# A change to a kernel

A Trainium2 kernel in Tile. Each change is traced through the code before it is run; then its result is given, and at the end why.

## The reference

~~~python
import numpy as np
def setup_inputs():
    batch, seq, heads, dim = (16, 512, 16, 64)
    return {'x': np.random.randn(batch, seq, heads, dim).astype(np.float32), 'cos': np.random.randn(seq, dim // 2).astype(np.float32), 'sin': np.random.randn(seq, dim // 2).astype(np.float32)}
def reference(x: np.ndarray, cos: np.ndarray, sin: np.ndarray) -> np.ndarray:
    batch, seq, heads, dim = x.shape
    half_dim = dim // 2
    x1, x2 = (x[..., :half_dim].copy(), x[..., half_dim:].copy())
    cos = cos[None, :, None, :].copy()
    sin = sin[None, :, None, :].copy()
    rotated_first = x1[..., :half_dim // 2] * cos[..., :half_dim // 2] - x1[..., half_dim // 2:] * sin[..., :half_dim // 2]
    rotated_second = x1[..., :half_dim // 2] * sin[..., :half_dim // 2] + x1[..., half_dim // 2:] * cos[..., :half_dim // 2]
    return np.concatenate([rotated_first, rotated_second, x2], axis=-1).astype(np.float32)
import numpy as _np_drawn
_drawn = setup_inputs
def setup_inputs():
    _np_drawn.random.seed(70126179)
    return _drawn()
~~~

## The kernel

This version passes the check below.

~~~python
from contextlib import ExitStack
import concourse.bass as bass
import concourse.tile as tile
from concourse import bass_utils, mybir
from concourse._compat import with_exitstack
@with_exitstack
def kernel_body(
    ctx: ExitStack,
    tc: tile.TileContext,
    x: bass.AP,
    cos: bass.AP,
    sin: bass.AP,
    out: bass.AP,
):
    nc = tc.nc
    fp32 = mybir.dt.float32
    P = 128
    B, S, H, D = x.shape
    Q = D // 4
    HF = D // 2
    K = 16
    T = B * S // (P * K)
    PB = S // K
    REP = P // PB
    R = H * D
    NS = 3
    KC = K // 2
    K0 = K // 4
    xf = x.rearrange("b s h d -> (b s h d)").rearrange("(t p f) -> t p f", t=T, p=P)
    of = out.rearrange("b s h d -> (b s h d)").rearrange("(t p f) -> t p f", t=T, p=P)
    cosf = cos.rearrange("(p k) j -> p (k j)", k=K)
    sinf = sin.rearrange("(p k) j -> p (k j)", k=K)
    const_pool = ctx.enter_context(tc.tile_pool(name="const", bufs=1))
    b_pool = ctx.enter_context(tc.tile_pool(name="bp", bufs=1, space=bass.MemoryType.PSUM))
    ring = const_pool.tile([P, NS, K, H, D], fp32)
    stage = const_pool.tile([PB, 2, K, HF], fp32)
    table = const_pool.tile([P, 2, K, 2, Q], fp32)
    def rows(t, lo, hi):
        return ring[:, t % NS, lo:hi].rearrange("p k h d -> p (k h d)")
    def load(t, lo=0, hi=K):
        nc.sync.dma_start(out=rows(t, lo, hi), in_=xf[t, :, lo * R : hi * R])
    def store(t, lo=0, hi=K):
        nc.sync.dma_start(out=of[t, :, lo * R : hi * R], in_=rows(t, lo, hi))
    nc.gpsimd.dma_start(out=stage[:, 0].rearrange("p k j -> p (k j)"), in_=cosf)
    nc.gpsimd.dma_start(out=stage[:, 1].rearrange("p k j -> p (k j)"), in_=sinf)
    load(0, 0, K0)
    load(0, K0, K)
    load(1)
    load(2, 0, KC)
    for r in range(REP):
        nc.vector.tensor_copy(
            out=table[r * PB : (r + 1) * PB].rearrange("p t k c j -> p (t k) c j"),
            in_=stage.rearrange("p t k j -> p (t k) j")[:, :, 0:Q]
            .unsqueeze(2)
            .to_broadcast((PB, 2 * K, 2, Q)),
        )
    C = table[:, 0].rearrange("p k c j -> p k (c j)")
    Sn = table[:, 1].rearrange("p k c j -> p k (c j)")
    def rotate(t, lo, hi):
        n = hi - lo
        x1 = ring[:, t % NS, lo:hi, :, 0:HF]
        c = C[:, lo:hi].unsqueeze(2).to_broadcast((P, n, H, HF))
        s = Sn[:, lo:hi].unsqueeze(2).to_broadcast((P, n, H, HF))
        b_full = b_pool.tile([P, KC, H, HF], fp32, name="b_t")
        b_t = b_full[:, 0:n]
        nc.vector.tensor_mul(out=b_t, in0=x1, in1=s)
        nc.vector.tensor_mul(out=x1, in0=x1, in1=c)
        nc.vector.tensor_sub(
            out=x1[:, :, :, 0:Q], in0=x1[:, :, :, 0:Q], in1=b_t[:, :, :, Q:HF]
        )
        nc.vector.tensor_add(
            out=x1[:, :, :, Q:HF], in0=x1[:, :, :, Q:HF], in1=b_t[:, :, :, 0:Q]
        )
    rotate(0, 0, K0)
    rotate(0, K0, (K0 + K) // 2)
    rotate(0, (K0 + K) // 2, K)
    store(0)
    load(2, KC, K)
    load(3)
    for t in range(1, T):
        rotate(t, 0, KC)
        rotate(t, KC, K)
        store(t)
_INS = ['x', 'cos', 'sin']
_OUTS = [((16, 512, 16, 64), 'float32')]
def kernel(**inputs):
    import numpy as _np
    import concourse.bacc as _bacc
    import concourse.tile as _tile
    from concourse import mybir as _mybir
    from concourse.bass_utils import run_bass_kernel_spmd as _run
    nc = _bacc.Bacc("TRN2", target_bir_lowering=False, num_devices=1)
    arrays, args = {}, []
    for name in _INS:
        a = _np.ascontiguousarray(inputs[name])
        if a.dtype.kind in "iu":
            a = a.astype(_np.int64)
        arrays[f"in_{name}_dram"] = a
        args.append(nc.dram_tensor(f"in_{name}_dram", a.shape, _mybir.dt.from_np(a.dtype), kind="ExternalInput").ap())
    for i, (shape, dtype) in enumerate(_OUTS):
        dt = _mybir.dt.from_np(_np.dtype(dtype))
        args.append(nc.dram_tensor(f"out_{i}_dram", shape, dt, kind="ExternalOutput").ap())
    with _tile.TileContext(nc) as tc:
        kernel_body(tc, *args)
    r = _run(nc, [arrays], core_ids=[0])
    got = tuple(r.results[0][f"out_{i}_dram"] for i in range(len(_OUTS)))
    return got[0]
~~~

## The check

Each version is built for the chip and then run in the instruction-level simulator with its race detector on. The run must end, and the outputs must be finite and agree with the reference within bounds. A version can fail by a data race, a semaphore race, a deadlock, NaN or inf, wrong values, a read of memory that it has not written, or a refusal by the build. The simulator fills memory that was never written with NaN and refuses most reads of bytes that still belong to an earlier tile. Tile gives a tile its slot at its first write; tiles of one tag take their slots in the order in which the code first writes them, while other ready work may be reordered; a deadlock over slots is found when the kernel is built.

## Change 1, to the kernel above

~~~diff
--- before.py
+++ after.py
@@ -26,34 +26,36 @@
     NS = 3
     KC = K // 2
     K0 = K // 4
-    xf = x.rearrange("b s h d -> (b s h d)").rearrange("(t p f) -> t p f", t=T, p=P)
-    of = out.rearrange("b s h d -> (b s h d)").rearrange("(t p f) -> t p f", t=T, p=P)
+    xf = x.rearrange("(t b) (j k) h d -> t j b (k h d)", t=T, k=K)
+    of = out.rearrange("(t b) (j k) h d -> t j b (k h d)", t=T, k=K)
     cosf = cos.rearrange("(p k) j -> p (k j)", k=K)
     sinf = sin.rearrange("(p k) j -> p (k j)", k=K)
     const_pool = ctx.enter_context(tc.tile_pool(name="const", bufs=1))
     b_pool = ctx.enter_context(tc.tile_pool(name="bp", bufs=1, space=bass.MemoryType.PSUM))
     ring = const_pool.tile([P, NS, K, H, D], fp32)
-    stage = const_pool.tile([PB, 2, K, HF], fp32)
+    stage = const_pool.tile([P, 2, K, HF], fp32)
     table = const_pool.tile([P, 2, K, 2, Q], fp32)
     def rows(t, lo, hi):
         return ring[:, t % NS, lo:hi].rearrange("p k h d -> p (k h d)")
     def load(t, lo=0, hi=K):
-        nc.sync.dma_start(out=rows(t, lo, hi), in_=xf[t, :, lo * R : hi * R])
+        nc.sync.dma_start(out=rows(t, lo, hi), in_=xf[t, :, :, lo * R : hi * R])
     def store(t, lo=0, hi=K):
-        nc.sync.dma_start(out=of[t, :, lo * R : hi * R], in_=rows(t, lo, hi))
-    nc.gpsimd.dma_start(out=stage[:, 0].rearrange("p k j -> p (k j)"), in_=cosf)
-    nc.gpsimd.dma_start(out=stage[:, 1].rearrange("p k j -> p (k j)"), in_=sinf)
+        nc.sync.dma_start(out=of[t, :, :, lo * R : hi * R], in_=rows(t, lo, hi))
+    nc.vector.memset(stage[:, :, :, 0:Q], 0.0)
+    first = stage.rearrange("(j b) t k i -> j b t (k i)", b=REP)
+    nc.gpsimd.dma_start(out=first[:, 0, 0], in_=cosf)
+    nc.gpsimd.dma_start(out=first[:, 0, 1], in_=sinf)
     load(0, 0, K0)
     load(0, K0, K)
     load(1)
     load(2, 0, KC)
-    for r in range(REP):
-        nc.vector.tensor_copy(
-            out=table[r * PB : (r + 1) * PB].rearrange("p t k c j -> p (t k) c j"),
-            in_=stage.rearrange("p t k j -> p (t k) j")[:, :, 0:Q]
-            .unsqueeze(2)
-            .to_broadcast((PB, 2 * K, 2, Q)),
-        )
+    nc.vector.stream_shuffle(
+        out=table.rearrange("p t k c j -> p (t k) c j"),
+        in_=stage.rearrange("p t k j -> p (t k) j")[:, :, 0:Q]
+        .unsqueeze(2)
+        .to_broadcast((P, 2 * K, 2, Q)),
+        mask=[p // REP * REP for p in range(32)],
+    )
     C = table[:, 0].rearrange("p k c j -> p k (c j)")
     Sn = table[:, 1].rearrange("p k c j -> p k (c j)")
     def rotate(t, lo, hi):
~~~

### Trace

1. The diff, hunk by hunk.
- `xf`, `of`: the DRAM views become `t j b (k h d)`, shape [4, 32, 4, 16384]. This alters the mapping of partitions to batch and sequence.
- `stage`: grows from [32, 2, 16, 32] to [128, 2, 16, 32] fp32.
- `load`, `store`: the DRAM side gets one more dim; `rows` is unchanged, [128, n·1024].
- New `nc.vector.memset(stage[:, :, :, 0:Q], 0.0)`.
- New view `first`; the two GpSimd DMAs write `first[:, 0, 0]` and `first[:, 0, 1]`.
- The four `tensor_copy` calls give way to one `stream_shuffle` over 128 partitions with a 32-entry mask.
- No pool tag, PSUM tile or explicit semaphore is touched.

2. Constants. B=16, S=512, H=16, D=64, Q=16, HF=32, K=16. T = 8192/2048 = 4, PB = 32, REP = 4, R = 1024, KC = 8, K0 = 4.

3. The new DRAM mapping. `(t b)` with t=4 gives b=4, and `(j k)` with k=16 gives j=32. `xf[t]` is [32, 4, 16384], walked j first, then b. Against the 128 rows of `rows`, partition p = 4j + b holds batch 4t + b, sequence positions 16j..16j+15.
- t=0, p=0: batch 0, s 0..15.
- t=0, p=5: batch 1, s 16..31.
- t=3, p=127: batch 15, s 496..511.
Before the change, p held j = p % 32. Now it holds j = p // 4, so the table on partition p has to carry row p // 4 of `cosf`.

4. Do load and store agree? `of` uses the same pattern and the same slice. `load(0, 0, K0)` moves 32·4·4096 elements into 128·4096, and the counts match. `(k h d)` is contiguous in DRAM (strides 1024, 64, 1), so a full row is 16384·4 = 65536 bytes, as before. The DRAM side is 3-D and the SBUF side 2-D; whether the builder pairs unequal ranks depends on lines that are not printed. The slowest dims, 32 and 128, are both divisible by 16. All 64 (t, b)·(j) blocks per batch group are covered once: 4·4 batches by 32 sequence blocks.

5. Space. `stage` takes 2·16·32·4 = 4096 bytes per partition in both versions, since the allocation reserves its bytes on all 128 partitions. `ring` is 196608 and `table` 4096, total 204800, unchanged and about 8 KiB below 208 KiB.

6. The cos and sin DMAs. `first[:, 0, 0]` is [32, 512]: dim 0 steps four partitions, and partition 4j receives `cosf[j]` at t=0, all 512 elements. `first[:, 0, 1]` puts `sinf[j]` at t=1 on the same partitions. Is a partition step of 4 legal here? The Trainium skill, "SBUF — State Buffer", demands a step of exactly one row in dim 0 for compute engines and refers DMAs to their own rule. The Trainium skill, "DMA: Bandwidth & Descriptors", warns of a non-leading dim that steps whole partitions. After the index `0` on b, the only partition step lies in dim 0, and the later dim is 512 contiguous elements inside the 1024-element row. The warned form is not present. Both sides are fp32, with no cast.

7. Order of memset and DMAs. The memset writes columns 0:16 of every (t, k) on all 128 partitions. The DMAs then overwrite partitions 0, 4, …, 124. Could the zeros land after the cos values? Both write the tile `stage`, the memset comes first in the code, and Tile tracks write-after-write through the tile's access history, so each DMA waits on the memset. The two DMAs write bytes 0..2047 and 2048..4095 of a row, which are disjoint.

8. Does the shuffle read unwritten bytes? Its input is `[:, :, 0:Q]` of the `p (t k) j` view, on all 128 partitions. The memset covers exactly that set: every t, every k, columns 0:16. Columns 16:32 on partitions not divisible by 4 stay unwritten, and no line reads them. The broadcast dim has step 0 and adds no bytes. The read is closed by the memset line.

9. Does the mask deliver row p // 4? The mask is [0,0,0,0,4,4,4,4,…,28,28,28,28]. The shuffle is a 32-way permute; read as output lane i taking input lane mask[i] in each group of 32 partitions:
- p=0..3 take partition 0, `cosf[0]`; needed 0.
- p=5 takes partition 4, `cosf[1]`; needed 5 // 4 = 1.
- p=70 = 64 + 6 takes 64 + 4 = 68, `cosf[17]`; needed 17.
- p=127 = 96 + 31 takes 124, `cosf[31]`; needed 31.
No source leaves its group of 32, so the routing limits between quadrants are not met. Every source is a partition the DMAs filled, so no zero reaches `table`. The builder's definition of `mask` is not printed; a mask with repeats only makes sense in this gather reading.

10. Operands of the shuffle. Input and output are SBUF fp32, both start at partition 0 and have shape [128, 32, 2, 16], with dim 0 stepping one row. There are three free dims, as in the removed copies. The instruction has one tensor input, so the hang for two inputs in different quadrants cannot arise. Whether `stream_shuffle` accepts a step-0 dim the Trainium skill does not say. The output names all 1024 elements of each `table` row once, and both halves c=0,1 get `cos[s, 0:16]`, which is what `rotate` needs for columns 0:16 and 16:32.

11. Neighbours on VectorE and removed waits. The order is memset, shuffle, then `tensor_mul(out=b_t, in0=x1, in1=s)`. The removed copies carried waits on the two DMAs and fed `C` and `Sn`. The shuffle reads `stage` and writes `table` under the same tile names, so Tile derives the same read-after-write edges. The chain memset, DMAs, shuffle has no cycle: the memset waits on nothing.

12. The ring. Tiles 0, 1, 2 use slots 0, 1, 2, and tile 3 uses slot 0. `load(3)` follows `store(0)` in the code, a write after a read of `ring`. `load(2, KC, K)` precedes `rotate(2, …)`. Rotation sizes are 4, 6, 6, then 8, 8, all within KC = 8. In DRAM the four stores write batches 0-3, 4-7, 8-11 and 12-15, which are disjoint bytes. Columns 32:64 pass through untouched.

13. Weighing. No fault was followed to a failure. The riskiest new access is the shuffle's read of all 128 partitions of `stage`, closed by `nc.vector.memset(stage[:, :, :, 0:Q], 0.0)`, with the values closed by `mask=[p // REP * REP for p in range(32)]`. What remains open is the builder's acceptance of the unequal-rank DMAs, the DMA destination with a partition step of 4 and the broadcast input of the shuffle; any of these would show as a refusal at build. The printed lines show no rule broken, so the forecast is a pass.

Verdict before the run: it passes the check (chance of passing: 66 in 100).

### Result

The version passed the check. It also gave the right result on a Trainium2 chip.

## Why change 1 passed

A near version read memory that it had not written, or went out of bounds:

~~~text
RuntimeError: Attempt to read data for sbuf tensor stage_62 (id: 7) accessed memory that's partially uninitialized
~~~

From that version to this one:

~~~diff
--- before.py
+++ after.py
@@ -42,4 +42,5 @@
     def store(t, lo=0, hi=K):
         nc.sync.dma_start(out=of[t, :, :, lo * R : hi * R], in_=rows(t, lo, hi))
+    nc.vector.memset(stage[:, :, :, 0:Q], 0.0)
     first = stage.rearrange("(j b) t k i -> j b t (k i)", b=REP)
     nc.gpsimd.dma_start(out=first[:, 0, 0], in_=cosf)
~~~

The change moves sequence block j from the partitions with p % 32 = j to those with p // 4 = j, so the `cos` and `sin` DMAs now write `first[:, 0, 0]` and `first[:, 0, 1]`, which lie on partitions 0, 4, …, 124 only: 32 of 128. The `stream_shuffle` names `stage.rearrange("p t k j -> p (t k) j")[:, :, 0:Q]` as its input, all 128 partitions. On the other 96 partitions the only writer of those bytes is `nc.vector.memset(stage[:, :, :, 0:Q], 0.0)`, which covers exactly the columns read.

The near version lacks that one line and stopped with "sbuf tensor stage_62 (id: 7) accessed memory that's partially uninitialized". The message names the tensor, not the instruction; the shuffle is the only reader of `stage`. The rule comes from the message read against the code: the whole input access pattern must be written, even where `mask=[p // REP * REP for p in range(32)]` selects only filled partitions. The earlier kernel needed no memset because its `stage` had 32 partitions and the two DMAs filled it completely.

The zeros do not reach `table`: the DMAs follow the memset on the same tile, and the mask takes partitions divisible by 4. The near version on a chip: not run; its values would likely not depend on the unselected partitions.

The trace in hindsight. Step 8 decided it: it matched the shuffle's 128-partition read to the memset's extent. One count in step 4 is false: "All 64 (t, b)·(j) blocks per batch group"; a value of t has 4·32 = 128 blocks, 512 in all. The coverage it concluded holds.

Steps 4, 6, 9 and 10 rested on builder behaviour that is not printed: pairing a 3-D DRAM side with a 2-D SBUF side, a DMA destination stepping four partitions, the gather reading of `mask`, and a step-0 input to `stream_shuffle`. The build accepted all of them, and the right result on the chip settles them for these shapes.

To carry over. When DMAs fill only every fourth partition of a tile and a `stream_shuffle` spreads them, compare the shuffle's whole input access pattern, not just the partitions its mask selects, with the bytes written before it.
